# A change to a kernel

A Trainium2 kernel in Tile. Each change is traced through the code before it is run; then its result is given, and at the end why.

## The reference

~~~python
import math
import jax, jax.numpy as jnp
from jax import lax
import numpy as np
D_MODEL = 1024
BATCH = 1
SEQ = 2048
DEPTH = 1
HG_HEADS = 4
HG_KDIM = 128
HG_VDIM = 128
HG_WIDTH = HG_HEADS * HG_KDIM
CHUNK = 32
LRU_WIDTH = 512
LRU_BLOCKS = 8
LRU_BLOCK_DIM = LRU_WIDTH // LRU_BLOCKS
CONV_WIDTH = 4
LRU_C = 8.0
D_MIX = HG_WIDTH + LRU_WIDTH
D_IN = 4 * HG_WIDTH + 2 * LRU_WIDTH
D_FF = -(-8 * D_MODEL // (3 * 256)) * 256
EPS = 1e-6
kernel_name = 'hybrid_hgrn2_rglru_parallel_heads'
def rms_norm(x, w):
    xf = x.astype(jnp.float32)
    y = xf * lax.rsqrt(jnp.mean(xf * xf, axis=-1, keepdims=True) + EPS)
    return (y * w.astype(jnp.float32)).astype(x.dtype)
def hgrn2_mix(q, f_logit, i, g, lb, norm_w):
    B, S, _ = q.shape
    out_dtype = q.dtype
    qf = jax.nn.silu(q.astype(jnp.float32))
    f = lb + (1.0 - lb) * jax.nn.sigmoid(f_logit.astype(jnp.float32))
    log_f = jnp.log(f)
    k = 1.0 - f
    v = i.astype(jnp.float32)
    n_chunks = S // CHUNK
    def to_chunks(t, d):
        return t.reshape(B, n_chunks, CHUNK, HG_HEADS, d).transpose(1, 0, 3, 2, 4)
    qc, kc, gc, vc = to_chunks(qf, HG_KDIM), to_chunks(k, HG_KDIM), to_chunks(log_f, HG_KDIM), to_chunks(v, HG_VDIM)
    causal = jnp.tril(jnp.ones((CHUNK, CHUNK), dtype=bool))
    def step(state, xs):
        q_, k_, lg, v_ = xs
        b = jnp.cumsum(lg, axis=-2)
        b_last = b[..., -1:, :]
        q_dec = q_ * jnp.exp(b)
        k_dec = k_ * jnp.exp(-b)
        scores = jnp.where(causal, jnp.einsum('bhtk,bhsk->bhts', q_dec, k_dec), 0.0)
        o = jnp.einsum('bhts,bhsv->bhtv', scores, v_) + jnp.einsum('bhtk,bhkv->bhtv', q_dec, state)
        k_state = k_ * jnp.exp(b_last - b)
        new_state = jnp.exp(b_last)[..., 0, :, None] * state + jnp.einsum('bhsk,bhsv->bhkv', k_state, v_)
        return new_state, o
    state0 = jnp.zeros((B, HG_HEADS, HG_KDIM, HG_VDIM), jnp.float32)
    _, o = lax.scan(step, state0, (qc, kc, gc, vc))
    o = o.transpose(1, 0, 3, 2, 4).reshape(B, S, HG_HEADS, HG_VDIM)
    o = o * lax.rsqrt(jnp.mean(o * o, axis=-1, keepdims=True) + EPS) * norm_w.astype(jnp.float32)
    o = o * jax.nn.silu(g.astype(jnp.float32).reshape(B, S, HG_HEADS, HG_VDIM))
    return o.reshape(B, S, HG_WIDTH).astype(out_dtype)
def rglru_mix(xb, gate_b, conv_w, conv_b, wa, ba, wx, bx, a_param):
    B, S, W = xb.shape
    out_dtype = xb.dtype
    x_pad = jnp.pad(xb, ((0, 0), (CONV_WIDTH - 1, 0), (0, 0)))
    xc = conv_b + sum(x_pad[:, tap:tap + S] * conv_w[tap] for tap in range(CONV_WIDTH))
    xc = xc.astype(jnp.float32)
    xblk = xc.reshape(B, S, LRU_BLOCKS, LRU_BLOCK_DIM)
    r = jax.nn.sigmoid(jnp.einsum('bsnd,nde->bsne', xblk, wa.astype(jnp.float32)).reshape(B, S, W) + ba)
    ig = jax.nn.sigmoid(jnp.einsum('bsnd,nde->bsne', xblk, wx.astype(jnp.float32)).reshape(B, S, W) + bx)
    log_a = -LRU_C * r * jax.nn.softplus(-a_param.astype(jnp.float32))
    a = jnp.exp(log_a)
    b_in = jnp.sqrt(-jnp.expm1(2.0 * log_a)) * (ig * xc)
    def combine(lhs, rhs):
        a1, b1 = lhs
        a2, b2 = rhs
        return a1 * a2, a2 * b1 + b2
    _, h = lax.associative_scan(combine, (a, b_in), axis=1)
    y = h * jax.nn.gelu(gate_b.astype(jnp.float32), approximate=True)
    return y.astype(out_dtype)
def setup_inputs(seed: int = 0) -> dict:
    key = jax.random.key(seed)
    ks = jax.random.split(key, 20)
    f32 = jnp.float32
    nrm = lambda k, shape, scale: (jax.random.normal(k, shape, f32) * scale)
    s_lru = jax.random.uniform(ks[12], (DEPTH, LRU_WIDTH), f32, 0.9, 0.999) ** (1.0 / LRU_C)
    return {
        'x': nrm(ks[0], (BATCH, SEQ, D_MODEL), 1.0),
        'mix_norm_w': 1.0 + nrm(ks[1], (DEPTH, D_MODEL), 0.02),
        'w_in': nrm(ks[2], (DEPTH, D_MODEL, D_IN), D_MODEL ** -0.5),
        'hg_lb': nrm(ks[3], (DEPTH + 1, HG_WIDTH), 0.5),
        'hg_norm_w': 1.0 + nrm(ks[4], (DEPTH, HG_VDIM), 0.02),
        'conv_w': nrm(ks[5], (DEPTH, CONV_WIDTH, LRU_WIDTH), CONV_WIDTH ** -0.5),
        'conv_b': nrm(ks[6], (DEPTH, LRU_WIDTH), 0.02),
        'lru_wa': nrm(ks[7], (DEPTH, LRU_BLOCKS, LRU_BLOCK_DIM, LRU_BLOCK_DIM), LRU_BLOCK_DIM ** -0.5),
        'lru_ba': nrm(ks[8], (DEPTH, LRU_WIDTH), 0.02),
        'lru_wx': nrm(ks[9], (DEPTH, LRU_BLOCKS, LRU_BLOCK_DIM, LRU_BLOCK_DIM), LRU_BLOCK_DIM ** -0.5),
        'lru_bx': nrm(ks[10], (DEPTH, LRU_WIDTH), 0.02),
        'lru_a': jnp.log(s_lru) - jnp.log1p(-s_lru),
        'w_out': nrm(ks[11], (DEPTH, D_MIX, D_MODEL), D_MIX ** -0.5),
        'ffn_norm_w': 1.0 + nrm(ks[13], (DEPTH, D_MODEL), 0.02),
        'w_gate_up': nrm(ks[14], (DEPTH, D_MODEL, 2 * D_FF), D_MODEL ** -0.5),
        'w_down': nrm(ks[15], (DEPTH, D_FF, D_MODEL), D_FF ** -0.5),
        'final_norm_w': 1.0 + nrm(ks[16], (D_MODEL,), 0.02),
    }
def reference(x, mix_norm_w, w_in, hg_lb, hg_norm_w, conv_w, conv_b, lru_wa, lru_ba,
              lru_wx, lru_bx, lru_a, w_out, ffn_norm_w, w_gate_up, w_down, final_norm_w):
    lb_all = jnp.cumsum(jax.nn.softmax(hg_lb.astype(jnp.float32), axis=0), axis=0)
    h = x
    for l in range(DEPTH):
        xn = rms_norm(h, mix_norm_w[l])
        proj = jnp.einsum('bsd,de->bse', xn, w_in[l])
        q, f_logit, i_v, g, lru_x, lru_gate = jnp.split(
            proj, [HG_WIDTH, 2 * HG_WIDTH, 3 * HG_WIDTH, 4 * HG_WIDTH, 4 * HG_WIDTH + LRU_WIDTH], axis=-1)
        o_hg = hgrn2_mix(q, f_logit, i_v, g, lb_all[l], hg_norm_w[l])
        o_lru = rglru_mix(lru_x, lru_gate, conv_w[l], conv_b[l], lru_wa[l], lru_ba[l],
                          lru_wx[l], lru_bx[l], lru_a[l])
        mixed = jnp.concatenate([o_hg, o_lru], axis=-1)
        h = h + jnp.einsum('bse,ed->bsd', mixed, w_out[l])
        hn = rms_norm(h, ffn_norm_w[l])
        gate, up = jnp.split(jnp.einsum('bsd,df->bsf', hn, w_gate_up[l]), 2, axis=-1)
        h = h + jnp.einsum('bsf,fd->bsd', jax.nn.silu(gate) * up, w_down[l])
    return rms_norm(h, final_norm_w)
_drawn_inputs = setup_inputs
def setup_inputs(seed=0):
    import zlib
    import numpy as np
    out = dict(_drawn_inputs(seed))
    spreads = {}
    factors = {'mix_norm_w': 3.557,
     'hg_norm_w': 6.789,
     'lru_ba': 29.469,
     'lru_bx': 26.912,
     'ffn_norm_w': 11.897,
     'final_norm_w': 8.159,
     'conv_b': 3.298}
    for name, (base, spread) in spreads.items():
        noise = np.random.default_rng([zlib.crc32(name.encode()), seed]).standard_normal(out[name].shape)
        drawn = base * np.exp(spread * noise) if base else spread * noise
        out[name] = __import__('jax').numpy.asarray(drawn.astype(out[name].dtype))
    for name, factor in factors.items():
        out[name] = (out[name] * factor).astype(out[name].dtype)
    return out
~~~

## The kernel

This version passes the check below. Parts that the changes do not touch are left out, as marked.

~~~python
from contextlib import ExitStack
import concourse.bass as bass
import concourse.tile as tile
from concourse import mybir
from concourse._compat import with_exitstack
from concourse.masks import make_identity
F32 = mybir.dt.float32
F32R = mybir.dt.float32r
AF = mybir.ActivationFunctionType
ALU = mybir.AluOpType
P = 128
SEQ = 2048
D = 1024
# ... lines 14 to 16 left out
DFF = 2816
NF = DFF // P
EPS = 1e-6
T = 1024
CW = 512
NC = T // CW
TPC = CW // P
NTT = T // P
SUB = 32
NPAIR = NF // 2
# ... lines 27 to 29 left out
def hybrid_layer(ctx: ExitStack, tc: tile.TileContext, x, x_t, norm_w, cols, w_in, gate_w, w_out, w_gu, w_down, out):
    nc = tc.nc
    const = ctx.enter_context(tc.tile_pool(name="const", bufs=1))
    sb = ctx.enter_context(tc.tile_pool(name="sb", bufs=1))
    small = ctx.enter_context(tc.tile_pool(name="small", bufs=2))
    psp = ctx.enter_context(tc.tile_pool(name="ps", bufs=4, space=bass.MemoryType.PSUM))
    dram = ctx.enter_context(tc.tile_pool(name="dram", bufs=1, space=bass.MemoryType.DRAM))
    def f(t):
        return t.bitcast(F32)
    def page(nm, dt=F32):
        return sb.tile([P, CW], dt, tag="pg", name=nm, bufs=16)
    def xin(nm):
        return sb.tile([P, CW], F32, tag="xin", name=nm, bufs=4)
    def block(nm, dt=F32R):
        return sb.tile([P, 4, CW], dt, tag="bt", name=nm, bufs=14)
    def wslot(nm, shape=(P, D)):
        return sb.tile(list(shape), F32R, tag="w", name=nm, bufs=9)
    def rawt(nm, shape=(P, D)):
        return sb.tile(list(shape), F32, tag="raw", name=nm, bufs=3)
    def late(nm):
        return sb.tile([P, CW], F32, tag="late", name=nm, bufs=5)
    def bank(nm):
        return psp.tile([P, CW], F32, tag="mm", name=nm)
    def aux(nm):
        return psp.tile([P, CW], F32, tag="aux", name=nm)
# ... lines 55 to 89 left out
    def parameters():
# ... lines 91 to 107 left out
        v.tensor_scalar(out=omlb, in0=lb, scalar1=-1.0, scalar2=1.0, op0=ALU.mult, op1=ALU.add)
# ... lines 109 to 114 left out
        v.tensor_scalar(out=zr, in0=ze, scalar1=2.0, scalar2=None, op0=ALU.add)
# ... lines 116 to 119 left out
        for c in (13.0, 11.0, 9.0, 7.0, 5.0, 3.0):
            v.scalar_tensor_tensor(out=zp, in0=zp, scalar=1.0 / c, in1=zs2, op0=ALU.add, op1=ALU.mult)
        v.scalar_tensor_tensor(out=zp, in0=zp, scalar=1.0, in1=zs, op0=ALU.add, op1=ALU.mult)
        v.tensor_scalar(out=zr, in0=za, scalar1=-1.0, scalar2=0.0, op0=ALU.mult, op1=ALU.max)
        v.scalar_tensor_tensor(out=zr, in0=zp, scalar=2.0, in1=zr, op0=ALU.mult, op1=ALU.add)
        v.tensor_scalar(out=msp, in0=zr, scalar1=8.0, scalar2=None, op0=ALU.mult)
        v.tensor_scalar(out=nmsp, in0=zr, scalar1=-8.0, scalar2=None, op0=ALU.mult)
        return lb, omlb, nomlb, msp, nmsp, gwh, gwl
    class Stream:
        def __init__(self, specs):
            self.specs, self.made, self.next = specs, {}, 0
# ... lines 131 to 137 stand in the diff
            self.made[i] = (hi, lo)
        def take(self, n=1):
            res = []
            for i in range(self.next, self.next + n):
                if i not in self.made:
                    self.emit(i)
                res.append(self.made.pop(i))
            self.next += n
            return res
        def ahead(self, n):
# ... lines 148 to 151 left out
    for half in range(2):
        for s in range(24):
            specs.append((w_in[s], f"in{half}_{s}"))
        for c in range(NC):
            for s in range(8):
                specs.append((w_out[s], f"o{half}_{c}_{s}"))
    ws = Stream(specs)
    def wvec(i, nm):
        t = rawt(nm)
        nc.sync.dma_start(out=t, in_=norm_w[i].partition_broadcast(P))
        return t
# ... lines 163 to 171 left out
    def split(dst, src, scale=None):
        if scale is None:
            nc.scalar.copy(out=dst[0], in_=src)
            v.tensor_tensor(out=dst[1], in0=src, in1=f(dst[0]), op=ALU.subtract)
        else:
            nc.scalar.activation(out=dst[0], in_=src, func=AF.Copy, scale=scale)
            v.scalar_tensor_tensor(out=dst[1], in0=src, scalar=scale, in1=f(dst[0]), op0=ALU.mult, op1=ALU.subtract)
    def act_tile(nm):
        return [[block(f"{nm}_{s}{n}") for n in range(2)] for s in range(2)]
    def part(xt, s, k, ts=slice(0, CW)):
        return xt[s][k // 4][:, k % 4, ts]
    def transposed(tt, n, src, nm):
        ps = aux("tp_%s_%d" % (nm, n))
# ... lines 185 to 187 left out
    def transpose_in(dst, tt, n, src, nm, scale=None):
        split([dst[s][n][:, :, tt * P : (tt + 1) * P] for s in range(2)], transposed(tt, n, src, nm), scale)
    def feat_mm(w, xt, nm):
        ps = bank(nm)
        whi, wlo = w
        for k in range(KT):
            hi, lo = part(xt, 0, k), part(xt, 1, k)
# ... lines 195 to 199 left out
    def tok_mm(w4, xt, tt, nm):
        ps = bank(nm)
        tsl = slice(tt * P, (tt + 1) * P)
        for k in range(KT):
            whi, wlo = w4[k // 2]
            ks = slice((k % 2) * CW, (k % 2 + 1) * CW)
            hi, lo = part(xt, 0, k, tsl), part(xt, 1, k, tsl)
# ... lines 207 to 210 left out
    def hg_pre(h, psq, psf, nm):
# ... lines 212 to 236 left out
        G = small.tile([P, TPC, 4], F32, tag="G", name="G" + nm)
# ... lines 238 to 244 left out
        QI, W = page("QI" + nm), page("W" + nm)
        qv, ev, nv, iv, wv = q5(sq), q5(eb), q5(nx), q5(QI), q5(W)
# ... lines 247 to 269 left out
        W, Wy, K, KU, G = (st[k] for k in ("W", "Wy", "K", "KU", "G"))
# ... lines 271 to 363 left out
        for tt in range(TPC):
# ... lines 365 to 391 left out
    def norm_steps(half, c):
        o = half * T + c * CW
        box = {}
        def stat(tt):
            nm = f"x{half}_{c}_{tt}"
            if tt == 0:
                box["dg"], box["pbc"] = late(f"dg{half}_{c}"), aux(f"tpb{half}_{c}")
            dg, pbc = box["dg"], box["pbc"]
            rs = rstd_of(load_x(half, c, tt, nm), nm)
            ts = slice(tt * P, (tt + 1) * P)
            nc.gpsimd.tensor_scalar(out=dg[:, ts], in0=ident, scalar1=rs, scalar2=None, op0=ALU.mult)
            nc.tensor.matmul(pbc[:, ts], lhsT=ones.broadcast_to([P, P]), rhs=dg[:, ts], start=True, stop=True)
        def apply(k):
            if k == 0:
                box["xn"] = act_tile(f"xn{half}_{c}")
            p = xin(f"xk{half}_{c}_{k}")
            nc.sync.dma_start(out=p, in_=x_t[k * P : (k + 1) * P, o : o + CW])
            v.scalar_tensor_tensor(
                out=p, in0=p, scalar=par[:, C_NW + k : C_NW + k + 1], in1=box["pbc"], op0=ALU.mult, op1=ALU.mult
            )
            split([part(box["xn"], s, k) for s in range(2)], p)
        return box, [lambda tt=tt: stat(tt) for tt in range(TPC)], [lambda k=k: apply(k) for k in range(KT)]
    def tt_(out, a, b, op, e=None):
# ... lines 415 to 510 stand in the diff
            n = len(names)
            hi, lo = (wslot(f"wgu{'hl'[z]}{i}_{self.nm}", (P, 2, CW)) for z in range(2))
            split((hi[:, 0:n, :], lo[:, 0:n, :]), self.raw.pop(i)[:, 0:n, :])
            for u, name in enumerate(names):
                self.op[name] = hi[:, u, :], lo[:, u, :]
    def product(ps, w, b, first):
        for k in range(4):
            ks = slice(k * P, (k + 1) * P)
            hi, lo = b[0][:, k, :], b[1][:, k, :]
            for n, (s, x) in enumerate(((0, hi), (1, hi), (0, lo))):
                nc.tensor.matmul(
                    ps, lhsT=w[s][:, ks], rhs=x, start=first and k + n == 0, stop=k == 3 and n == 2, skip_group_check=not first
                )
    quads = [(half, j, m) for half in range(2) for j in range(NPAIR) for m in range(2)]
    made = {}
    def sums(q):
        if q < len(quads) and q not in made:
            half, j, m = quads[q]
            made[q] = Sums(q % NQ, f"{half}_{j}_{m}")
        return made.get(q)
    def sums_start(q):
        s = sums(q)
# ... lines 533 to 545 stand in the diff
            end = stop and half == 0
            for i, name in enumerate(ORDER):
                product(dst[name], s.op.pop(name), bops[name], name in ("p1", "p5", "p2"))
                if name == "p1":
                    e1 = page("e1" + nm)
                    nc.scalar.copy(out=e1, in_=ba)
                elif name == "p5":
                    e5 = page("e5" + nm)
                    nc.scalar.copy(out=e5, in_=bb)
                elif name == "p6":
                    e2 = page("e2" + nm)
                    nc.scalar.copy(out=e2, in_=ba)
                elif name == "p3":
                    tt_(e2, e2, bb, ADD)
# ... lines 560 to 562 left out
                    else:
                        tt_(e2, e2, sg12, MUL)
                        a21 = e2
                elif name == "p7":
                    tt_(e5, e5, ba, ADD)
# ... lines 568 to 570 left out
                    else:
                        v.scalar_tensor_tensor(out=e5, in0=e5, scalar=-1.0, in1=sg22, op0=MUL, op1=MUL)
                        a22 = e5
                elif name == "p2":
                    tt_(e1, e1, bc_, ADD)
# ... lines 576 to 578 left out
                    else:
                        tt_(e1, e1, sg11, MUL)
                        a11 = e1
                else:
                    if m == 0:
                        sg21 = page("sg21" + nm)
# ... lines 585 to 659 stand in the diff
            sums_f[half, g] = small.tile([P, 4], F32, tag="sf", name=f"sf{half}_{g}", bufs=8)
        ss = sums_f[half, g]
        junk = late(f"jf{half}_{g}_{n}")
# ... lines 663 to 669 stand in the diff
            rs = ss[:, 2:3]
            v.scalar_tensor_tensor(out=rs, in0=ss[:, 0:1], scalar=EPS, in1=ss[:, 1:2], op0=ADD, op1=ADD)
            nc.gpsimd.tensor_tensor(out=rs, in0=rs, in1=mhalf[:, 0:1], op=ALU.pow)
        else:
            rs = rstd_of(hp, f"f{half}_{g}")
        for n in range(2):
            nsl = slice(n * CW, (n + 1) * CW)
            v.scalar_tensor_tensor(out=hp[n], in0=hp[n], scalar=rs, in1=fin[g][:, nsl], op0=MUL, op1=MUL)
            nc.sync.dma_start(out=out[r0 : r0 + P, nsl], in_=hp[n])
    fin = {}
    DORDER = ("p1", "p2", "p6", "p5", "p3", "p7", "p4")
# ... lines 681 to 729 stand in the diff
                seq[s][0].fetch(seq[s][1])
        def make(s, part):
# ... lines 732 to 738 stand in the diff
        fetch(1)
        for tt in range(TPC):
            residual_load(half, hp, tt, 0)
        for s, (gr, i) in enumerate(seq):
            name, nm = DORDER[i], gr.nm
            end = gr is groups[-1]
            if name in ("p1", "p5"):
                ma = [bank(f"pda{name[1]}_{tt}_{nm}") for tt in range(TPC)]
            elif name in ("p6", "p7"):
                mb = [aux(f"pdb{name[1]}_{tt}_{nm}") for tt in range(TPC)]
            ps_ = mb if name in ("p6", "p7", "p4") else ma
            a, w = gr.a.pop(name), gr.w.pop(name)
            first = name in ("p1", "p6", "p5", "p7")
            for tt in range(TPC):
                tsl = slice(tt * P, (tt + 1) * P)
                ps = ps_[tt]
                for q in range(gr.n):
                    ahi, alo = (a[q // 2][z][:, q % 2, tsl] for z in range(2))
                    whi, wlo = (w[z][:, q, :] for z in range(2))
                    for n, (x, y) in enumerate(((ahi, whi), (ahi, wlo), (alo, whi))):
                        nc.tensor.matmul(
                            ps, lhsT=x, rhs=y, start=first and q + n == 0, stop=q == gr.n - 1 and n == 2, skip_group_check=not first
                        )
                h00, h01 = hp[tt]
                h10, h11 = hp[TPC + tt]
                if name == "p1":
                    if tt not in u2:
                        u2[tt] = late(f"u2_{tt}_{nm}")
                        nc.scalar.copy(out=u2[tt], in_=ps)
                    else:
# ... lines 769 to 809 stand in the diff
        if half == 0:
            xt = [norm_first()]
            ws.ahead(4)
            nb, stats, applies = norm_steps(0, 1)
            for f_ in stats:
                f_()
            later = []
            lb, omlb, nomlb, msp, nmsp, gwh, gwl = parameters()
        for c in range(NC):
            if c == 1 and half == 0:
                for f_ in applies:
                    f_()
                xt.append(nb["xn"])
            xn = xt[c]
            if c == 0:
                wv = ws.take(4)
                vts = []
            vt = block(f"v{half}_{c}", F32)
            vts.append(vt)
            for tt in range(TPC):
                ps = tok_mm(wv, xn, tt, f"pv{half}_{c}_{tt}")
                nc.scalar.copy(out=vt[:, tt, :], in_=ps)
                if later:
                    later.pop(0)()
        ys = [block(f"y{half}_{c}", F32) for c in range(NC)]
        pend = []
        def run_pending():
            for p in pend:
                p.pop(0)()
            pend[:] = [p for p in pend if p]
        for s in range(8):
            i = s // 2
            ws.ahead(2)
            wa, wb = ws.take(2)
            ws.ahead(2)
            for c in range(NC):
# ... lines 846 to 849 left out
                if s % 2 == 0:
                    st = hg_pre(i, pa, pb, nm)
                    nxt = [
                        lambda i=i, st=st, c=c, nm=nm: hg_mid(i, c, st, vts[c], nm),
                        lambda i=i, st=st, c=c, nm=nm: hg_post(i, st, vts[c], nm),
                    ]
                else:
# ... lines 857 to 865 stand in the diff
            for tt in range(TPC):
                ps = tok_mm(wg, xt[c], tt, f"pg{half}_{c}_{tt}")
                run_pending()
                sg = page(f"sg{half}_{c}_{tt}")
                nc.scalar.activation(out=sg, in_=ps, func=AF.Silu)
                v.tensor_tensor(out=vts[c][:, tt, :], in0=vts[c][:, tt, :], in1=sg, op=ALU.mult)
            mx = act_tile(f"mx{half}_{c}")
            for tt in range(TPC):
                transpose_in(mx, tt, 0, vts[c][:, tt, :], f"o{half}_{c}_{tt}", par[:, C_HN : C_HN + 1])
            for u in range(NU):
                split([part(mx, s, 4 + u) for s in range(2)], ys[c][:, u, :])
            mixes.append(mx)
        wffn = wvec(1, f"wffn{half}")
        if half == 0:
            boxes, steps = [], [[], []]
            for c in range(NC):
                nb, stats, applies = norm_steps(1, c)
# ... lines 883 to 889 stand in the diff
            for n in range(2):
                p = hp[g][n]
                v.scalar_tensor_tensor(out=p, in0=p, scalar=rs, in1=wffn[:, n * CW : (n + 1) * CW], op0=MUL, op1=MUL)
        def turn_h(half, g, hp):
            nm = f"hs{half}_{g}"
            for n in range(2):
                pt = transposed(g, n, hp[g][n], nm)
                q = late(f"ht{nm}_{n}")
                nc.scalar.copy(out=q.rearrange("p (k t) -> p k t", t=P), in_=pt)
                nc.sync.dma_start(
                    out=hn_d[half][n][:, :, g * P : (g + 1) * P].rearrange("k p t -> p k t"), in_=q.rearrange("p (k t) -> p k t", t=P)
                )
        later, turns = [], []
        for c in range(NC):
            todo = len(steps[c])
            for n in range(2):
                wo = ws.take(4)
                for tt in range(TPC):
                    g = c * TPC + tt
                    nm = f"h{half}_{g}_{n}"
                    xr = xin("xr" + nm)
                    nc.sync.dma_start(out=xr, in_=x[t0 + g * P : t0 + (g + 1) * P, n * CW : (n + 1) * CW])
                    ps = tok_mm(wo, mixes[c], tt, "po" + nm)
# ... lines 913 to 915 left out
                    if n == 1:
                        later.append(lambda half=half, g=g, wffn=wffn, hp=hp: scale_h(half, g, wffn, hp))
                        turns.append(lambda half=half, g=g, hp=hp: turn_h(half, g, hp))
                    if (n, c) != (1, 1):
                        if len(turns) > 2 or (n == 0 and turns):
                            turns.pop(0)()
                        if later:
                            later.pop(0)()
                    i = n * TPC + tt + 1
                    while steps[c] and todo - len(steps[c]) < -(-todo * i // 8):
                        steps[c].pop(0)()
                    if half == 1 and c == 1 and n == 1 and tt == 0:
                        sums_start(0)
                        sums(0).make(0)
                        sums(0).done.add(0)
        later = [lambda a=later, b=turns, i=i: ([a.pop(0)()] if a else 0, b.pop(0)() if i > 1 and b else 0) for i in range(7)]
        later = [f for a in later for f in ((lambda: None, a) if half else (a,))]
        if half == 0:
            xt = [b["xn"] for b in boxes]
        else:
            first = sums(0)
            for i in range(1, 3):
                first.make(i)
# ... lines 939 to 962 stand in the diff
    a = {k: np.asarray(t) for k, t in i.items()}
    W = 512
    def by_rows(w):
        n = w.shape[1] // W
        w = w.reshape(4, 2, P, n, W).transpose(3, 0, 2, 1, 4)
        return w.reshape(n * 4, P, D)
    def by_cols(w):
        n = w.shape[1] // P
        return w.reshape(KT, P, n, P).transpose(2, 1, 0, 3).reshape(n, P, D)
    def by_quads(w):
        t = by_cols(w).reshape(2, NPAIR, 2, P, 2, W)
        return t.transpose(2, 4, 1, 0, 3, 5).reshape(4, 2 * NPAIR, P, W)
    w = a["w_in"][0]
    q, f_, v_, g_, lx, lg = (w[:, j * W : (j + 1) * W] for j in range(6))
    units = [by_rows(v_)]
    for j in range(4):
        s = slice(j * P, (j + 1) * P)
        units += [by_cols(t[:, s]) for t in (q, f_, lx, lg)]
    units.append(by_rows(g_))
    def col(t):
        return t.reshape(-1, 4, P).transpose(2, 0, 1).reshape(P, -1)
    cols = [col(t) for t in (a["hg_lb"], a["conv_w"][0], a["conv_b"], a["lru_ba"], a["lru_bx"], a["lru_a"])]
    cols = np.concatenate(cols + [a["mix_norm_w"][0].reshape(KT, P).T, a["hg_norm_w"][0][:, None]], axis=1)
    gate_w = np.zeros((P, 2, NU, P), np.float32)
    for m, t in enumerate((a["lru_wa"][0], a["lru_wx"][0])):
# ... lines 988 to 990 left out
    return {
        "x": a["x"][0],
        "x_t": a["x"][0].T,
        "norm_w": np.stack([a["mix_norm_w"][0], a["ffn_norm_w"][0], a["final_norm_w"]]),
        "cols": cols,
        "w_in": np.concatenate(units, axis=0),
# ... lines 997 to 1003 stand in the diff
    import concourse.bacc as bacc
    from concourse.bass_utils import run_bass_kernel_spmd
    laid = _layout(inputs)
    nc = bacc.Bacc("TRN2", target_bir_lowering=False, num_devices=1, dynamic_dma_scratch_size=1024)
    arrays, args = {}, []
    for name in _INS:
        t = np.ascontiguousarray(laid[name])
        arrays["in_" + name] = t
        args.append(nc.dram_tensor("in_" + name, t.shape, mybir.dt.from_np(t.dtype), kind="ExternalInput").ap())
    o = nc.dram_tensor("out_h", (SEQ, D), mybir.dt.float32, kind="ExternalOutput").ap()
# ... lines 1014 to 1016 left out
    return r.results[0]["out_h"].reshape(1, SEQ, D)
~~~

## The check

Each version is built for the chip and then run in the instruction-level simulator with its race detector on. The run must end, and the outputs must be finite and agree with the reference within bounds. A version can fail by a data race, a semaphore race, a deadlock, NaN or inf, wrong values, a read of memory that it has not written, or a refusal by the build. The simulator fills memory that was never written with NaN and refuses most reads of bytes that still belong to an earlier tile. Tile gives a tile its slot at its first write; tiles of one tag take their slots in the order in which the code first writes them, while other ready work may be reordered; a deadlock over slots is found when the kernel is built. The race detector takes semaphore waits and drains, with what follows from them, as order. Queue order serves between TensorE's matmuls and transposes, except in the row-tile case below; on another engine it does not order a compute instruction's write after an earlier compute instruction's read, whatever the distance. It also counts as data races, when nothing orders them, two engines on one PSUM bank and 32-partition quadrant, reads included; two matmuls from different row tiles of one tiling mode into one bank and quadrant; and two Pool instructions in which different Q7 cores both read or both write the same 16 partitions, the cores being counted from each operand's start partition. A wait on an engine's compute instruction covers its earlier compute instructions. Most reads of SBUF or PSUM bytes last written under another tensor's name are refused, padding included.

## Change 1, to the kernel above

~~~diff
--- before.py
+++ after.py
@@ -131,7 +131,7 @@
         def emit(self, i):
             src, nm = self.specs[i]
             raw = rawt("raw_" + nm)
-            nc.sync.dma_start(out=raw, in_=src)
+            self.last = nc.sync.dma_start(out=raw, in_=src)
             hi, lo = wslot("whi_" + nm), wslot("wlo_" + nm)
             nc.scalar.copy(out=hi, in_=raw)
             v.tensor_tensor(out=lo, in0=raw, in1=f(hi), op=ALU.subtract)
@@ -415,96 +415,101 @@
         (e or v).tensor_tensor(out=out, in0=a, in1=b, op=op)
     LET = dict(p1="a", p2="b", p3="c", p4="d", p5="e", p6="f", p7="g")
     ADD, SUB_, MUL = ALU.add, ALU.subtract, ALU.mult
-    def acts(src, nm, direct):
-        ops = {}
-        held = []
+    def acts(src, nm):
+        ops, held, pages = {}, [], {}
         def put(name, k, p, scale=None):
+            if name not in ops:
+                ops[name] = [block(f"act_{LET[name]}{s}_{nm}") for s in range(2)]
             split([ops[name][s][:, k, :] for s in range(2)], p, scale)
-        pages = {}
-        def open_(names):
-            for name in names:
-                ops[name] = [block(f"act_{LET[name]}{s}_{nm}") for s in range(2)]
+        def get(k, n, c, t, mk):
+            p = mk(f"{t}{k}_{nm}")
+            nc.sync.dma_start(out=p, in_=src[n][k, :, c * CW : (c + 1) * CW])
+            return p
         def early(k):
-            if k == 0:
-                open_(("p1", "p5"))
-            b11, b12 = (xin(f"{t}{k}_{nm}") for t in ("b11e_", "b12e_"))
-            for p, c in ((b11, 0), (b12, 1)):
-                nc.sync.dma_start(out=p, in_=src[0][k, :, c * CW : (c + 1) * CW])
+            b11, b12 = get(k, 0, 0, "b11e_", xin), get(k, 0, 1, "b12e_", xin)
             put("p1", k, b11)
             tt_(b12, b11, b12, SUB_)
             put("p5", k, b12)
         def load(k):
-            if k == 0:
-                open_(("p1", "p5", "p6", "p3", "p7", "p2", "p4") if direct else ("p6", "p3", "p7"))
-            b11, b12 = (xin(f"{t}{k}_{nm}") for t in ("b11_", "b12_"))
-            b21, b22 = ((late if direct else page)(f"{t}{k}_{nm}") for t in ("b21_", "b22_"))
-            for p, n, c in ((b11, 0, 0), (b12, 0, 1), (b22, 1, 1), (b21, 1, 0)):
-                nc.sync.dma_start(out=p, in_=src[n][k, :, c * CW : (c + 1) * CW])
-            pages[k] = b11, b12, b21, b22
+            pages[k] = [get(k, n, c, t, mk) for n, c, t, mk in ((0, 0, "b11_", xin), (0, 1, "b12_", xin), (1, 1, "b22_", page), (1, 0, "b21_", page))]
         def one(k):
-            b11, b12, b21, b22 = pages[k]
-            if direct:
-                put("p1", k, b11)
+            b11, b12, b22, b21 = pages[k]
             tt_(b11, b11, b12, SUB_)
-            if direct:
-                put("p5", k, b11)
         def two(k):
-            b11, b12, b21, b22 = pages[k]
+            b11, b12, b22, b21 = pages[k]
             tt_(b11, b11, b22, ADD)
             put("p6", k, b11, -1.0)
             tt_(b12, b22, b12, SUB_)
             put("p3", k, b22)
             put("p7", k, b12)
-            if direct:
-                put("p2", k, b21)
-                tt_(b21, b11, b21, SUB_)
-                put("p4", k, b21)
-                return
             tt_(b22, b11, b21, SUB_)
             held.append((b21, b22))
         def rest(i):
-            name = ("p2", "p4")[i]
-            ops[name] = [block(f"act_{LET[name]}{s}_{nm}") for s in range(2)]
             for k in range(4):
-                put(name, k, held[k][i])
+                put(("p2", "p4")[i], k, held[k][i])
+        def mid(k):
+            b11, b12, b22 = get(k, 0, 0, "b11m_", xin), get(k, 0, 1, "b12m_", xin), get(k, 1, 1, "b22m_", xin)
+            tt_(b11, b11, b12, SUB_)
+            tt_(b11, b11, b22, ADD)
+            put("p6", k, b11, -1.0)
+            put("p3", k, b22)
+        def third(k):
+            b12, b22 = get(k, 0, 1, "b12t_", xin), get(k, 1, 1, "b22t_", xin)
+            tt_(b12, b22, b12, SUB_)
+            put("p7", k, b12)
+        def fourth(k):
+            put("p2", k, get(k, 1, 0, "b21f_", xin))
+        def fifth(k):
+            b11, b12, b22, b21 = (get(k, n, c, t, xin if n == 0 else late) for n, c, t in ((0, 0, "b11v_"), (0, 1, "b12v_"), (1, 1, "b22v_"), (1, 0, "b21v_")))
+            tt_(b11, b11, b12, SUB_)
+            tt_(b22, b22, b21, SUB_)
+            tt_(b11, b11, b22, ADD)
+            put("p4", k, b11)
+        def four(f_):
+            return [lambda k=k: f_(k) for k in range(4)]
         steps = [lambda: load(0)]
         for k in range(4):
             steps.append(lambda k=k: (one(k), load(k + 1) if k < 3 else None))
             steps.append(lambda k=k: two(k))
-        if direct:
-            return ops, steps, []
-        return ops, [[lambda k=k: early(k) for k in range(4)], steps], [lambda: rest(0), lambda: rest(1)]
+        return ops, [four(early), steps], [lambda: rest(0), lambda: rest(1)], [four(f_) for f_ in (early, mid, third, fourth, fifth)]
     ORDER = ("p1", "p5", "p6", "p3", "p7", "p2", "p4")
     PIECE = 2
     NQ = 2 * NPAIR
-    gu_s = [[dram.tile([PIECE, P, CW], F32, name=f"gus{i}_{p}") for p in range(NQ // PIECE)] for i in range(4)]
-    def combine(p, step):
-        qs = slice(p * PIECE, (p + 1) * PIECE)
-        a11, a12, a21, a22 = (w_gu[i, qs] for i in range(4))
-        s1, s2, s3, s4 = (gu_s[i][p] for i in range(4))
+    def sum_tiles(n, nm):
+        return [
+            [dram.tile([min(PIECE, n - p), P, CW], F32, name=f"{nm}{i}_{p}") for p in range(0, n, PIECE)] for i in range(4)
+        ]
+    gu_s, dn_s = sum_tiles(NQ, "gus"), sum_tiles(NPAIR, "dns")
+    def combine(w, sums_, p, step):
+        s1, s2, s3, s4 = (sums_[i][p] for i in range(4))
+        n = s1.shape[0]
+        a11, a12, a21, a22 = (w[i, p * PIECE : p * PIECE + n] for i in range(4))
         if step == 0:
-            for s, a in ((s1, a21), (s3, a11), (s2, a11), (s4, a12)):
-                nc.sync.dma_start(out=s, in_=a)
+            with tc.issue_after(ws.last.ins):
+                for s, a in ((s1, a21), (s3, a11), (s2, a11), (s4, a12)):
+                    nc.sync.dma_start(out=s, in_=a)
         else:
             for s, a in (((s1, a22), (s3, a21)), ((s2, s1),), ((s4, s2),))[step - 1]:
                 nc.gpsimd.dma_start(out=s, in_=a, accum_op=ADD, max_dma_last_dim=8192)
-    combines = [
-        [lambda p=t - k, k=k: combine(p, k) for k in range(4) if 0 <= t - k < NQ // PIECE] for t in range(NQ // PIECE + 3)
-    ]
+    pieces = [(w_gu, gu_s, p) for p in range(NQ // PIECE)] + [(w_down, dn_s, p) for p in range(len(dn_s[0]))]
+    def combines(t):
+        for i, piece in enumerate(pieces):
+            step, odd = divmod(t - 3 * i // 2, 2)
+            if not odd and 0 <= step < 4:
+                combine(*piece, step)
+    def summed(w, sums_, name, j, n):
+        i = {"p1": 0, "p2": 1, "p4": 3}.get(name)
+        if i is not None:
+            return w[i, j : j + n]
+        return sums_[{"p5": 0, "p6": 1, "p7": 2, "p3": 3}[name]][j // PIECE][j % PIECE : j % PIECE + n]
     class Sums:
         def __init__(self, q, nm):
             self.q, self.nm, self.op, self.raw, self.done = q, nm, {}, {}, set()
-        def source(self, name):
-            q = self.q
-            i = {"p1": 0, "p2": 1, "p4": 3}.get(name)
-            if i is not None:
-                return w_gu[i, q]
-            return gu_s[{"p5": 0, "p6": 1, "p7": 2, "p3": 3}[name]][q // PIECE][q % PIECE]
         def load(self, i):
             names = ORDER[2 * i : 2 * i + 2]
             r = rawt(f"raw{i}_{self.nm}", (P, 2, CW))
             for u, name in enumerate(names):
-                nc.sync.dma_start(out=r[:, u, :], in_=self.source(name))
+                nc.sync.dma_start(out=r[:, u, :], in_=summed(w_gu, gu_s, name, self.q, 1)[0])
             self.raw[i] = r
         def make(self, i):
             names = ORDER[2 * i : 2 * i + 2]
@@ -533,13 +538,14 @@
         for i in range(3):
             s.load(i)
     def ffn_up(half, bops, between=()):
-        between = list(between)
+        between, chores = list(between), []
         q0 = half * NQ
         for q in range(q0, q0 + NQ):
             _, j, m = quads[q]
             nm = f"{half}_{j}_{m}"
             s, nxt = sums(q), sums(q + 1)
             mk = bank if m == 0 else aux
+            run, chores = chores, []
             ba, bb, bc_ = (mk(f"quad_{i}_{nm}") for i in "abc")
             dst = dict(p1=ba, p5=bb, p6=ba, p3=bb, p7=ba, p2=bc_, p4=ba)
             stop = q == q0 + NQ - 1
@@ -585,75 +591,48 @@
                         nc.scalar.activation(out=sg21, in_=ba, func=AF.Silu, scale=-1.0)
                     else:
                         v.scalar_tensor_tensor(out=sg21, in0=ba, scalar=-1.0, in1=sg21, op0=MUL, op1=MUL)
-                        store(half, j, a11, sg21, a21, a22)
+                        chores = store(half, j, a11, a21, sg21, a22)
                 ahead(s, nxt, i, end)
+                if run:
+                    run.pop(0)()
                 if between:
                     between.pop(0)()
             made.pop(q)
+        for f_ in chores:
+            f_()
     def ahead(s, nxt, i, end):
-        for t, k in ((s, {0: 1, 2: 2, 3: 3}.get(i)), (None if end else nxt, {5: 0}.get(i))):
+        for t, k in ((s, {0: 1, 1: 2, 3: 3}.get(i)), (None if end else nxt, {4: 0}.get(i))):
             if t is not None and k is not None and k not in t.done:
                 t.make(k)
                 t.done.add(k)
         for t, k in ((s, {0: 3}.get(i)), (None if end else nxt, {2: 0, 4: 1, 6: 2}.get(i))):
             if t is not None and k is not None and k not in t.raw and k not in t.done:
                 t.load(k)
-    def store(half, j, a11, a12, a21, a22):
-        if (half, j) in PLAIN:
-            for u, c, p in ((0, 0, a11), (1, 0, a12), (0, 1, a21), (1, 1, a22)):
-                nc.sync.dma_start(out=a_d[half][2 * j + u][c], in_=p)
-            return
-        s1, s2, s3, s4 = (xin(f"as{i}_{half}_{j}") for i in range(4))
-        tt_(s1, a21, a22, ADD)
-        tt_(s2, s1, a11, SUB_)
-        tt_(s3, a11, a21, SUB_)
-        tt_(s4, a12, s2, SUB_)
-        for name, p in (("p1", a11), ("p2", a12), ("p4", a22), ("p5", s1), ("p6", s2), ("p7", s3), ("p3", s4)):
-            nc.sync.dma_start(out=ao_d[half][name][j], in_=p)
+    def store(half, j, b11, b12, b21, b22):
+        t1, u, t3, t4 = (xin(f"as{i}_{half}_{j}") for i in range(4))
+        def sums_of():
+            tt_(t1, b11, b12, SUB_)
+            tt_(u, t1, b22, ADD)
+            tt_(t3, b22, b12, SUB_)
+            tt_(t4, u, b21, SUB_)
+        ops = (("p1", b11), ("p2", b21), ("p3", b22), ("p5", t1), ("p6", u), ("p7", t3), ("p4", t4))
+        if j < SPLIT:
+            sums_of()
+            for name, p in ops:
+                nc.sync.dma_start(out=ao_d[half][name][j], in_=p)
+            return []
+        def keep_(name, p):
+            hl = [sb.tile([P, CW], F32R, tag="late", name=f"ah{z}_{name}_{half}_{j}", bufs=5) for z in range(2)]
+            split(hl, p, -1.0 if name == "p6" else None)
+            for z in range(2):
+                nc.sync.dma_start(out=as_d[half][name][z][j - SPLIT], in_=f(hl[z]))
+        todo = [lambda name=name, p=p: keep_(name, p) for name, p in ops]
+        return [lambda: (sums_of(), todo[0]())] + todo[1:]
     def residual(half):
         hp = [[page(f"hd{half}_{g}_{n}") for n in range(2)] for g in range(NTT)]
         return hp
     def residual_load(half, hp, g, n):
         nc.sync.dma_start(out=hp[g][n], in_=h_d[half][g][n])
-    def down_plain(half, c, fs, hp, extra, ahead=()):
-        banks = [[(bank if n == 0 else aux)(f"pd{half}_{c}_{tt}_{n}") for n in range(2)] for tt in range(TPC)]
-        ops = {}
-        def ready(i):
-            if i >= len(fs) or i in ops:
-                return
-            f = fs[i]
-            nm = f"d{half}_{c}_{f}"
-            p = xin("a" + nm)
-            nc.sync.dma_start(out=p, in_=a_d[half][f][c])
-            a = wslot("a" + nm, (P, 2, CW))
-            split([a[:, s, :] for s in range(2)], p)
-            raw = rawt("raw_" + nm)
-            nc.sync.dma_start(out=raw, in_=w_down[f])
-            hi, lo = wslot("whi_" + nm), wslot("wlo_" + nm)
-            split((hi, lo), raw)
-            ops[i] = (a, hi, lo)
-        ready(0)
-        for i in range(len(fs)):
-            ready(i + 1)
-            ready(i + 2)
-            a, whi, wlo = ops.pop(i)
-            for tt in range(TPC):
-                tsl = slice(tt * P, (tt + 1) * P)
-                for n in range(2):
-                    ps, nsl = banks[tt][n], slice(n * CW, (n + 1) * CW)
-                    nc.tensor.matmul(ps, lhsT=a[:, 0, tsl], rhs=whi[:, nsl], start=(i == 0), stop=False)
-                    nc.tensor.matmul(ps, lhsT=a[:, 0, tsl], rhs=wlo[:, nsl], start=False, stop=False)
-                    nc.tensor.matmul(ps, lhsT=a[:, 1, tsl], rhs=whi[:, nsl], start=False, stop=(i == len(fs) - 1))
-                    if i == len(fs) - 1:
-                        tt_(hp[c * TPC + tt][n], hp[c * TPC + tt][n], ps, ADD)
-                if i == len(fs) - 1 and tt < len(ahead):
-                    ahead[tt]()
-            if extra:
-                extra.pop(0)()
-        for f_ in ahead[TPC:]:
-            f_()
-        for tt in range(TPC):
-            finish(half, c * TPC + tt, hp[c * TPC + tt])
     sums_f = {}
     def square(half, g, n, p):
         if (half, g) not in sums_f:
@@ -663,7 +642,11 @@
         nc.scalar.activation(out=junk, in_=p, func=AF.Square, scale=1.0 / 32.0, accum_out=ss[:, n : n + 1])
     def finish(half, g, hp):
         if g not in fin:
-            fin[g] = wvec(2, f"wfin{half}_{g}") if g % TPC == 0 else fin[g - 1]
+            if g % TPC == 0:
+                fin[g] = sb.tile([P, D], F32, tag="w", name=f"wfin{half}_{g}", bufs=9)
+                nc.sync.dma_start(out=fin[g], in_=norm_w[2].partition_broadcast(P))
+            else:
+                fin[g] = fin[g - 1]
         r0 = half * T + g * P
         if (half, g) in sums_f:
             ss = sums_f[half, g]
@@ -681,49 +664,42 @@
     class Group:
         def __init__(self, half, j0, n):
             self.half, self.j0, self.n, self.nm = half, j0, n, f"{half}_{j0}"
-            self.a, self.w, self.b, self.raws, self.t2 = {}, {}, None, {}, None
-        def load(self):
-            wv = w_down[2 * self.j0 : 2 * (self.j0 + self.n)].rearrange("(g u) p (n w) -> u n p g w", u=2, n=2)
-            self.b = {}
-            for u, n in ((0, 0), (1, 0), (0, 1), (1, 1)):
-                t = block(f"wd{'ab'[u]}{'xy'[n]}_{self.nm}", F32)
-                nc.sync.dma_start(out=t[:, 0 : self.n, :], in_=wv[u, n])
-                self.b[u, n] = t
+            self.a, self.w, self.raws, self.wraw = {}, {}, {}, {}
+            self.split = j0 >= SPLIT
+        def parts(self):
+            return [(k, min(2, self.n - k)) for k in range(0, self.n, 2)]
         def fetch(self, i):
             name = DORDER[i]
+            t = block(f"wr_{LET[name]}_{self.nm}", F32)
+            for k, m in self.parts():
+                nc.sync.dma_start(out=t[:, k : k + m, :], in_=summed(w_down, dn_s, name, self.j0 + k, m).rearrange("g p t -> p g t"))
+            self.wraw[i] = t
+            if self.split:
+                return
             rs = []
-            for k in range(0, self.n, 2):
-                m = min(2, self.n - k)
+            for k, m in self.parts():
                 r = rawt(f"ra_{LET[name]}{k}_{self.nm}", (P, 2, CW))
                 j = self.j0 + k
                 nc.sync.dma_start(out=r[:, 0:m, :], in_=ao_d[self.half][name][j : j + m].rearrange("g p t -> p g t"))
                 rs.append(r)
             self.raws[i] = rs
         def make(self, i, part):
-            name, n, b = DORDER[i], self.n, self.b
+            name, n = DORDER[i], self.n
             if part == 0:
                 self.w[name] = [block(f"wd_{LET[name]}{s}_{self.nm}") for s in range(2)]
                 self.a[name] = [[wslot(f"aop_{LET[name]}{s}{k}_{self.nm}", (P, 2, CW)) for s in range(2)] for k in range(0, n, 2)]
-                if name == "p6":
-                    self.t2 = block(f"wdt_{self.nm}", F32)
-                    tt_(self.t2[:, 0:n, :], b[1, 1][:, 0:n, :], b[0, 0][:, 0:n, :], SUB_)
-            k = 2 * (part % 2)
-            m = min(n, k + 2)
+                if self.split:
+                    for (k, m), t in zip(self.parts(), self.a[name]):
+                        j = self.j0 - SPLIT + k
+                        for z in range(2):
+                            nc.sync.dma_start(out=f(t[z])[:, 0:m, :], in_=as_d[self.half][name][z][j : j + m].rearrange("g p t -> p g t"))
+            k, m = self.parts()[part % 2]
             if part < 2:
-                x = {"p1": b[0, 0], "p2": b[1, 0], "p5": b[0, 0], "p3": b[1, 1], "p7": b[0, 1], "p4": b[1, 0]}.get(name, self.t2)
-                split([self.w[name][s][:, k:m, :] for s in range(2)], x[:, k:m, :])
-            else:
-                split([t[:, 0 : m - k, :] for t in self.a[name][k // 2]], self.raws[i][k // 2][:, 0 : m - k, :])
-            if part == 1:
-                d, x, y = {
-                    "p1": (b[0, 0], b[0, 1], b[0, 0]),
-                    "p6": (b[0, 1], b[1, 1], b[0, 1]),
-                    "p5": (b[1, 0], b[1, 0], self.t2),
-                }.get(name, (None, None, None))
-                if d is not None:
-                    tt_(d[:, 0:n, :], x[:, 0:n, :], y[:, 0:n, :], SUB_)
-    def down_quads(half, groups, hp, last):
-        groups = [Group(half, j0, n) for j0, n in groups]
+                split([self.w[name][s][:, k : k + m, :] for s in range(2)], self.wraw[i][:, k : k + m, :])
+            elif not self.split:
+                split([t[:, 0:m, :] for t in self.a[name][k // 2]], self.raws[i][k // 2][:, 0:m, :], -1.0 if name == "p6" else None)
+    def down_quads(half, hp, extra, after):
+        groups = [Group(half, j0, n) for j0, n in ((0, 4), (4, 4), (8, 3))]
         seq = [(g, i) for g in groups for i in range(7)]
         def fetch(s):
             if s < len(seq):
@@ -732,7 +708,6 @@
             if s < len(seq):
                 seq[s][0].make(seq[s][1], part)
         u2 = {}
-        groups[0].load()
         fetch(0)
         for q in range(4):
             make(0, q)
@@ -769,41 +744,46 @@
                         tt_(u2[tt], u2[tt], ps, ADD)
                 elif name == "p2":
                     tt_(h00, h00, ps, ADD)
-                    if end and last:
+                    if end:
                         square(half, tt, 0, h00)
                 elif name == "p6":
                     tt_(u2[tt], u2[tt], ps, ADD)
                     if end:
-                        for p in (h01, h10, h11):
-                            tt_(p, p, u2[tt], ADD)
+                        for p, op in ((h10, ADD), (h01, SUB_), (h11, SUB_)):
+                            tt_(p, p, u2[tt], op)
                 elif name == "p5":
-                    tt_(h11, h11, ps, ADD)
+                    tt_(h11, h11, ps, SUB_)
                 elif name == "p3":
-                    tt_(h01, h01, ps, ADD)
-                    if end and last:
+                    tt_(h10, h10, ps, ADD)
+                    if end:
+                        square(half, TPC + tt, 0, h10)
+                elif name == "p7":
+                    tt_(h11, h11, ps, SUB_)
+                    if end:
+                        square(half, TPC + tt, 1, h11)
+                        finish(half, TPC + tt, hp[TPC + tt])
+                else:
+                    tt_(h01, h01, ps, SUB_)
+                    if end:
                         square(half, tt, 1, h01)
-                        finish(half, tt, hp[tt])
-                elif name == "p7":
-                    tt_(h11, h11, ps, ADD)
-                    if end and last:
-                        square(half, TPC + tt, 1, h11)
-                else:
-                    tt_(h10, h10, ps, ADD)
-                    if end and last:
-                        square(half, TPC + tt, 0, h10)
-                        finish(half, TPC + tt, hp[TPC + tt])
+                        after.append(lambda tt=tt: finish(half, tt, hp[tt]))
+                        if half == 1:
+                            after.pop()()
                 make(s + 1, tt)
                 if tt == 1:
                     fetch(s + 2)
                 if s < 3:
                     residual_load(half, hp, *((tt, 1), (TPC + tt, 1), (TPC + tt, 0))[s])
-            if name == "p5" and not end:
-                groups[groups.index(gr) + 1].load()
+                for f_ in extra.pop((s, tt), ()):
+                    f_()
     h_d = [[[dram.tile([P, CW], F32, name=f"h{i}_{g}_{n}") for n in range(2)] for g in range(NTT)] for i in range(2)]
     hn_d = [[dram.tile([4, P, T], F32, name=f"hn{i}_{n}") for n in range(2)] for i in range(2)]
-    PLAIN = [(0, j) for j in range(8, NPAIR)]
-    a_d = {0: {2 * j + u: [dram.tile([P, CW], F32, name=f"a{2 * j + u}_{c}") for c in range(2)] for _, j in PLAIN for u in range(2)}}
-    ao_d = [{name: dram.tile([NPAIR, P, CW], F32, name=f"ao{i}_{name}") for name in ORDER} for i in range(2)]
+    SPLIT = 8
+    ao_d = [{name: dram.tile([SPLIT, P, CW], F32, name=f"ao{i}_{name}") for name in ORDER} for i in range(2)]
+    as_d = [
+        {name: [dram.tile([NPAIR - SPLIT, P, CW], F32, name=f"as{i}{z}_{name}") for z in range(2)] for name in ORDER}
+        for i in range(2)
+    ]
     bops = {}
     for half in range(2):
         t0 = half * T
@@ -857,9 +837,7 @@
                     r = lru_pre(i, pa, pb, nm)
                     nxt = [lambda i=i, r=r, c=c, nm=nm: lru_post(i, *r, ys[c], nm)]
                 pend.append(nxt)
-                if half == 0 and combines:
-                    for f_ in combines.pop(0):
-                        f_()
+                combines(half * 16 + s * NC + c)
         wg = ws.take(4)
         mixes = []
         for c in range(NC):
@@ -883,7 +861,7 @@
                 boxes.append(nb)
                 steps[c] = stats + applies
         else:
-            bops[0], steps, last = acts(hn_d[0], "0", False)
+            bops[0], steps, last, _ = acts(hn_d[0], "0")
         hp = {}
         def scale_h(half, g, wffn, hp):
             rs = rstd_of(hp[g], f"hs{half}_{g}")
@@ -939,24 +917,26 @@
                 first.done.add(i)
                 last.pop(0)()
     for half in range(2):
-        ffn_up(half, bops[half], later if half == 0 else ())
-        hp = residual(half)
+        ffn_up(half, bops[half], later)
+        hp, later = residual(half), []
+        extra = {}
         if half == 0:
-            down_quads(0, ((0, 4), (4, 4)), hp, False)
-            bops[1], steps, last = acts(hn_d[1], "1", True)
-            extra = steps + last
-            q = 2 * NPAIR
+            bops[1], _, _, (early, mid, third, fourth, fifth) = acts(hn_d[1], "1")
+            for k in range(4):
+                extra[4, k] = [early[k]]
+                extra[8 + k, 2] = [mid[k]]
+            q = NQ
             def first(i):
-                if i == 0:
-                    sums_start(q)
-                else:
-                    sums(q).make(i - 1)
-                    sums(q).done.add(i - 1)
-            for c in range(NC):
-                down_plain(0, c, range(16, NF), hp, extra, [lambda i=i: first(i) for i in range(4)] if c == 1 else ())
+                sums(q).make(i)
+                sums(q).done.add(i)
+            extra[20, 0] = [lambda: sums_start(q), third[0], third[1]]
+            extra[20, 1] = [third[2], third[3]]
+            extra[20, 2] = [lambda: first(0), fourth[0], fourth[1]]
+            extra[20, 3] = [fourth[2], fourth[3]]
+        down_quads(half, hp, extra, later)
+        if half == 0:
+            later = fifth + later
             fin.clear()
-        else:
-            down_quads(1, ((0, 4), (4, 4), (8, 3)), hp, True)
 _INS = ["x", "x_t", "norm_w", "cols", "w_in", "gate_w", "w_out", "w_gu", "w_down"]
 def _layout(i):
     import numpy as np
@@ -997,7 +977,7 @@
         "gate_w": gate_w.reshape(P, D),
         "w_out": by_rows(a["w_out"][0]),
         "w_gu": by_quads(a["w_gate_up"][0]),
-        "w_down": a["w_down"][0].reshape(NF, P, D),
+        "w_down": a["w_down"][0].reshape(NPAIR, 2, P, 2, W).transpose(3, 1, 0, 2, 4).reshape(4, NPAIR, P, W),
     }
 def kernel(**inputs):
     import numpy as np
~~~

### Trace

1. Hunks in order.
 - `emit` keeps the DMA handle in `self.last`.
 - `acts` loses `direct`; blocks (tag `bt`, 14) open lazily in `put`, and the staged loaders `mid`, `third`, `fourth`, `fifth` use `xin` (4) and `late` (5).
 - `combine` covers `w_gu` and `w_down` through new DRAM tiles `dns`; `issue_after` is used.
 - `ffn_up` gains `chores`; `ahead` makes pair 2 and next pair 0 earlier.
 - `store` takes b11..b22; for j>=8 it stores split halves into `as_d`.
 - `down_plain` is gone. `finish` takes its weights from tag `w` (9).
 - `Group` reads summed weights; signs change in `down_quads`; four of the eight finishes of half 0 are deferred.
 - `extra` is keyed by (s, tt). `_layout` gives `w_down` as (4, 11, 128, 512).

2. Combine schedule. `NQ // PIECE` = 11 pieces for gate/up. `sum_tiles(11, ...)` gives p = 0,2,..,10, so 6 pieces, the last of size 1. For i=0, steps run at t=0,2,4,6; for i=8, at 12..18; for i=16, `3*16//2` = 24, at t=24,26,28,30. The last call is t = 16+14+1 = 31. Every step is issued. At p=5 for down, `w[i, 10:11]` matches shape [1,P,CW]. `s2 += s1` comes at step 2, after `s1 += a22` at step 1; Tile orders both through the tile accesses, so the accumulate hazard that the Trainium skill's DMA page describes is met by waits.

3. Is `ws.last` set at t=0? `ws.take(4)` runs at c=0, before the s loop, and the first half's earlier `ws.ahead(4)` emits too. It is an earlier instruction, and the earlier `raw` tiles whose slots it may wait for have their last reads ahead of the combine too, so a NoSync edge to it forms no cycle here.

4. Algebra of down. The layout index is (n,u), so a11 = (n0,u0), a12 = (n0,u1), a21 = (n1,u0), a22 = (n1,u1). Sums: s1=a21+a22, s2=a11+s1, s3=a11+a21, s4=a12+s2. The operand B is (u,c). In `ffn_up`, e1 is (u0,c0), the variable `a21` (e2 = p1+p6+p5+p3) is (u0,c1), `sg21` is (u1,c0), and `a22` is (u1,c1). The call `store(half, j, a11, a21, sg21, a22)` therefore fills b11,b12,b21,b22 properly.

5. With t1=b11-b12, T2=t1+b22, T3=b22-b12, T4=T2-b21 and p6 using -T2: C11=p1+p2; C12=p1+p6+p5+p3; C21=-(p1+p6+p7+p4); C22=-(p1+p6+p5+p7). C12 is (n0,c1) = h10 and C21 is (n1,c0) = h01. Code: `for p, op in ((h10, ADD), (h01, SUB_), (h11, SUB_))`; p5 and p7 subtract from h11; the p3 bank holds p5+p3 and adds to h10; the p4 bank holds p7+p4 and subtracts from h01. All signs agree. The -1.0 is applied once on either path, in `keep_` or in `make`.

6. Norm sums. h00 is squared at p2, h10 at p3, h11 at p7, h01 at p4, each after its last update. `finish(TPC+tt)` at p7 has both columns; `finish(tt)` at p4 has both.

7. Activation operands for half 1. `mid` puts -(b11-b12+b22) and b22; `third` puts b22-b12; `fourth` puts b21; `fifth` forms (b11-b12)+(b22-b21) = T4. Is p4 read before it is written? `fifth` pops at i=0..3 of the first quad, and `bops["p4"]` is looked up at i=6. The last of `hn_d[1]` (g=4..7) is written by the turns run inside `ffn_up(0)`, ahead of `early`.

8. Tag `bt`, 14 slots. Down, step s: w_s 2, w_{s+1} 2, raw s+1 and s+2: at most 6. With early 4 that is 10. With mid 8 more are held in all; at s=9, `make` of step 10 gives 8+2+2+1 = 13, and after `fetch` 13 again, since raw 10 is dead by then. At s=20: 8 + w_20 2 + third 2 + fourth 2 = 14. `fifth` needs 2 after w_20 dies, and those matmuls depend on nothing of `fifth`. It fits.

9. Tag `w`, 9 slots. `fin.clear()` runs before the deferred finishes, so `finish(0,0)` makes `wfin0_0` in `ffn_up(1)`, and half 1 finds g=0 in `fin`, so this tile lives to the end. Its contents are norm_w[2], correct for half 1 as well. `ffn_up(1)`: at most pairs 2, 3 and next 0, 6 tiles plus 1. Down half 1: 4+4+1 = 9. At s=19, `finish(1,4)` adds `wfin1_4` before `make(20,0)`: 1+1+4+4 = 10. Is that a cycle? The last p4 operand waits for a p7 operand, whose last reader is a matmul at tt=3 of s=19. That matmul needs only p7 operands and aux banks already allocated, not p4's. The finishes at p7 need `wfin1_4`, which has its slot first. So this is a stall rather than a cycle. In half 0 the same point gives 9.

10. Tag `pg`, 16. Eight pages of half 0 stay for the deferred finishes; hp[4..7] are freed at p7. Quad 0 of half 1 writes e1,e5,e2 and sg21, 4 of the 8 left, and the finishes pop at i=4,5,6 and i=0 next. Chores for j>=8 hold 4 pages over a quad of 4: 8.

11. Tags `xin`, `late`, `raw`. Chores take four `xin` at their first call, and no `fifth` overlaps them (q 22 to 23 against j>=8). `mid` takes 3. `keep_` takes 2 `late`; `u2` takes 4 plus one junk = 5. Raw: pairs load as before, and `make(2)` at i=1 has raw 2 from the previous quad's i=6 or from `sums_start`.

12. Group 8 with n=3: parts are (0,2),(2,1). `as_d[...][j : j+m]` with j = 0 and 2 covers size 3, written for j=8,9,10. Matmul q=2 reads tile 1, index 0, which is written. `dns` is sliced at 8//2=4 and at 10//2=5 with length 1.

13. Legality of `nc.sync.dma_start(out=f(t[z])[:, 0:m, :], in_=as_d...)`: both sides are F32, so there is no cast on HWDGE, which the Trainium skill's DMA page would forbid. The bits are already rounded by the split. Matmul then reads the tile as F32R, written through an F32 view; whether the builder demands an F32R-typed producer the Trainium skill does not say. This is the chief doubt left.

14. PSUM: still four `mm` and four `aux` banks; the removed `down_plain` took its own groups with it. The new `tt_` reads follow their own bank's matmuls through Tile's dependencies.

15. Weighing: no fault was found in values, slots or order. The riskiest accesses are the F32 view of the F32R operand, closed for values by `split(hl, p, ...)` before the store, and the tenth `w` tile, closed by the p7 matmuls not depending on p4. The forecast is a pass, with a build refusal over the F32R producer as the main alternative.

Verdict before the run: it passes the check (chance of passing: 72 in 100).

### Result

The version passed the check. It also gave the right result on a Trainium2 chip.

## Why change 1 passed

A near version produced NaN or inf:

~~~text
NonfiniteError: dns1_10_155 has 65536 nan elements, 100%
~~~

From that version to this one:

~~~diff
--- before.py
+++ after.py
@@ -494,8 +494,8 @@
     pieces = [(w_gu, gu_s, p) for p in range(NQ // PIECE)] + [(w_down, dn_s, p) for p in range(len(dn_s[0]))]
     def combines(t):
-        for step in range(4):
-            i = t - 2 * step
-            if i >= 0 and i % 2 == 0 and i // 2 < len(pieces):
-                combine(*pieces[i // 2], step)
+        for i, piece in enumerate(pieces):
+            step, odd = divmod(t - 3 * i // 2, 2)
+            if not odd and 0 <= step < 4:
+                combine(*piece, step)
     def summed(w, sums_, name, j, n):
         i = {"p1": 0, "p2": 1, "p4": 3}.get(name)
~~~

The addition most easily broken is the combine schedule. `combines(half * 16 + s * NC + c)` supplies only t = 0 to 31, while `pieces` has 11 gate/up entries and 6 down entries, 17 in all. With `divmod(t - 3 * i // 2, 2)`, piece i starts at (3 * i) // 2 and runs its four steps two calls apart. The last piece, i = 16, runs at t = 24, 26, 28 and 30, so every sum is complete before `down_quads` reads it.

The near version ran piece i at t = 2i + 2·step. For i = 16 the copy step would need t = 32, which is never called. Piece 15 would get only its copies at t = 30, and piece 14 its steps 0 and 1.

The message names `dns1_10`. By `f"{nm}{i}_{p}"` that is sum index 1 of the down piece at p = 10, the last of the 17. Its 65536 elements are 1·128·512, all NaN, because nothing wrote it. The rule comes from the code (the range of t) and from the check: the simulator fills unwritten memory with NaN.

The signs, norm order and tile lifetimes also hold: p6 is negated once, and the `w` stall resolves because the s = 19 matmuls need no p4 operand.

The trace in hindsight. Step 2 decided it: it placed piece 16 at t = 24 to 30 against a last call of 31, exactly where the near version broke. Step 8 is false in "raws s+1 and s+2: at most 6": raw s+1 is dead once `make(s + 1, 1)` has run, before `fetch(s + 2)`, so the count is 2+2+1 = 5. It is also false in "With early 4 that is 10", which should be 9. Its later totals of 13 and 14 recount correctly. Step 13 left open whether an F32R matmul operand may be filled through an F32 view by DMA; the build and the chip run settle that for this case. Step 9's tenth `w` tile is a stall, and the build found no cycle.

To carry over. When work is spread over a fixed number of calls and the list of work grows, compute the call at which the last item's last step runs, and compare it with the last call made.
